# A change to a kernel

A Trainium2 kernel in raw Bass. Each change is traced through the code before it is run; then its result is given, and at the end why.

## The inputs

From the reference program:

~~~python
D_MODEL = 1024
BATCH = 1
SEQ = 512
DEPTH = 1
GRID_W = 64
MEM_LEN = 256
HEAD_DIM = 64
NA_HEADS = 8
NA_WIDTH = NA_HEADS * HEAD_DIM
CONV_WIDTH = D_MODEL - NA_WIDTH
MIX_WIDTH = NA_WIDTH + CONV_WIDTH
CONV_K = 3
NA_WIN_ROWS = 8
NA_WIN_COLS = 16
MEM_HEADS = 4
MEM_HEAD_DIM = 128
MEM_WIDTH = MEM_HEADS * MEM_HEAD_DIM
N_EXPERTS = 16
EC_CAPACITY_FACTOR = 2
EXPERT_FF = 2048
LN_EPS = 1e-5
DN_ALPHA = (2 * DEPTH) ** 0.25
DN_BETA = (8 * DEPTH) ** -0.25
kernel_name = "hybrid_na2d_shortconv_memxattn_ecmoe"
_drawn_inputs = setup_inputs
def setup_inputs(seed: int = 0) -> dict:
    key = jax.random.key(seed)
    ks = jax.random.split(key, 20)
    nrm = lambda k, shape, scale: jax.random.normal(k, shape, jnp.float32) * scale
    L = DEPTH
    return {
        "x": nrm(ks[0], (BATCH, SEQ, D_MODEL), 1.0),
        "mem": nrm(ks[1], (BATCH, MEM_LEN, D_MODEL), 1.0),
        "w_in": nrm(ks[2], (L, D_MODEL, 3 * NA_WIDTH + 3 * CONV_WIDTH), D_MODEL ** -0.5),
        "na_rpb": nrm(ks[3], (L, NA_HEADS, 2 * NA_WIN_ROWS - 1, 2 * NA_WIN_COLS - 1), 0.1),
        "conv_w": nrm(ks[4], (L, CONV_K, CONV_WIDTH), CONV_K ** -0.5),
        "w_mix_out": nrm(ks[5], (L, MIX_WIDTH, D_MODEL), MIX_WIDTH ** -0.5 * DN_BETA),
        "ln1_g": 1.0 + nrm(ks[6], (L, D_MODEL), 0.02),
        "ln1_b": nrm(ks[7], (L, D_MODEL), 0.02),
        "w_mem_q": nrm(ks[8], (L, D_MODEL, MEM_WIDTH), D_MODEL ** -0.5),
        "w_mem_k": nrm(ks[9], (L, D_MODEL, MEM_WIDTH), D_MODEL ** -0.5),
        "w_mem_v": nrm(ks[10], (L, D_MODEL, MEM_WIDTH), D_MODEL ** -0.5),
        "w_mem_out": nrm(ks[11], (L, MEM_WIDTH, D_MODEL), MEM_WIDTH ** -0.5 * DN_BETA),
        "ln2_g": 1.0 + nrm(ks[12], (L, D_MODEL), 0.02),
        "ln2_b": nrm(ks[13], (L, D_MODEL), 0.02),
        "w_router": nrm(ks[14], (L, D_MODEL, N_EXPERTS), D_MODEL ** -0.5),
        "w_exp_gate": nrm(ks[15], (L, N_EXPERTS, D_MODEL, EXPERT_FF), D_MODEL ** -0.5),
        "w_exp_up": nrm(ks[16], (L, N_EXPERTS, D_MODEL, EXPERT_FF), D_MODEL ** -0.5),
        "w_exp_down": nrm(ks[17], (L, N_EXPERTS, EXPERT_FF, D_MODEL), EXPERT_FF ** -0.5 * DN_BETA),
        "ln3_g": 1.0 + nrm(ks[18], (L, D_MODEL), 0.02),
        "ln3_b": nrm(ks[19], (L, D_MODEL), 0.02),
    }
def setup_inputs(seed=0):
    import zlib
    import numpy as np
    out = dict(_drawn_inputs(seed))
    spreads = {}
    factors = {'na_rpb': 8.0,
     'ln1_b': 2.804,
     'ln3_g': 24.741,
     'ln3_b': 24.153,
     'ln2_g': 2.678,
     'ln2_b': 3.719}
    for name, (base, spread) in spreads.items():
        noise = np.random.default_rng([zlib.crc32(name.encode()), seed]).standard_normal(out[name].shape)
        drawn = base * np.exp(spread * noise) if base else spread * noise
        out[name] = __import__('jax').numpy.asarray(drawn.astype(out[name].dtype))
    for name, factor in factors.items():
        out[name] = (out[name] * factor).astype(out[name].dtype)
    return out
~~~

## The kernel

This version passes the check below. Parts that the changes do not touch are left out, as marked.

~~~python
from contextlib import ExitStack
import concourse.bass as bass
import numpy as np
from concourse import mybir
F32 = mybir.dt.float32
F32R = mybir.dt.float32r
ALU = mybir.AluOpType
ACT = mybir.ActivationFunctionType
AX = mybir.AxisListType.X
P = 128
D, S, M = 1024, 512, 256
KT, TT, MT = D // P, S // P, M // P
GRID_W, ROWS = 64, S // 64
# ... lines 14 to 16 left out
MH = 4
E, CAP, FF = 16, 64, 2048
PAIRS = E // 2
ALPHA = float(2 ** 0.25)
EPS = 1e-5
FMIN = float(np.finfo(np.float32).min)
SLOT = 4096
SLOTS = 8
FIRST = 3
EXTRA = 8
EXTRAS = 2
CPE = 12
# ... lines 29 to 32 left out
C_ID, C_TRI, C_ONE, C_RANK, C_MASK = 0, 128, 256, 384, 448
C_N = C_MASK + 3 * 2 * 16
def shape_constants():
# ... lines 36 to 43 left out
    for kind, g in enumerate((0, 1, 3)):
# ... lines 45 to 60 left out
PIECES = 24
PIECE_CHUNK = [c for c in (0, 1, 2, 5, 6, 7) for _ in range(4)]
PIECE_PJ = list(range(12)) + list(range(PJ_C, PJ_OUT))
OUT_K = (4, 6, 0, 2)
OUT_ORDER = [(k + 4) % KT for k in range(KT)]
POOL_GROUPS, DVE_GROUPS = (0, 1, 4, 5), (2, 3, 6, 7)
# ... lines 67 to 74 stand in the diff
        def sb(name, *shape):
            return ctx.enter_context(nc.sbuf_tensor(name, [P, *shape], F32))
        def sem(name):
            return ctx.enter_context(nc.semaphore(name))
        ring = sb("ring", SLOTS * SLOT)
        res = sb("res", TT, D)
        xT = sb("xT", KT, S)
        yt = sb("yt", SLOT)
        work = sb("work", 6 * 512)
        kv = sb("kv", 2048)
        ln = sb("ln", 2, D)
# ... lines 86 to 88 left out
        stat = sb("stat", 96)
        def parts(name, tensor, at, *shape):
            return nc.alloc_sbuf_tensor_at(name, [P, *shape], F32R, offset=nc.lookup_mloc(tensor).addr + 4 * at)
# ... lines 92 to 94 left out
        y_hi = parts("y_hi", yt, 0, KT, S)
# ... lines 96 to 98 left out
        o_hi = parts("o_hi", yt, 2048, MH, S)
        o_lo = parts("o_lo", xT, 0, MH, S)
        mo_w = [parts("mo_hi", ring, SLOT, MH, D), parts("mo_lo", ring, 2 * SLOT, MH, D)]
# ... lines 102 to 107 left out
        mem_tok = yt[:, 0:2048].rearrange("p (t d) -> p t d", t=MT)
        rpb_win = ln[:, :, :].rearrange("p a d -> p (a d)").rearrange("p (h n) -> p h n", h=NAH)
        taps_out = yt[:, 2048:4096].rearrange("p (m t) -> p m t", m=4)
        cq = yt[:, 0:2048].rearrange("p (h t) -> p h t", h=MH)
# ... lines 112 to 115 left out
        vm = kv[:, 1024:2048].rearrange("p (a n) -> p a n", a=MT)
        ident = cst[:, C_ID:C_ID + P]
        y_acc = xT[:, :, :].rearrange("p k t -> p (k t)").rearrange("p (t d) -> p t d", t=TT)
        xeT = yt[:, 0:1024].rearrange("p (k n) -> p k n", k=KT)
        hidT = yt[:, 1024:1536].rearrange("p (s n) -> p s n", s=4)
        ye = yt[:, 1536:2560]
# ... lines 122 to 127 stand in the diff
        gate = kv[:, 64:128].rearrange("p (i t e) -> p i t e", i=PAIRS, t=TT)
        aff = kv[:, 128:192].rearrange("p (t e) -> p t e", t=TT)
        mask_tok = kv[:, 192:256].rearrange("p (t e) -> p t e", t=TT)
        afft, chosen, top8 = work[0:E, 0:512], work[0:E, 512:1024], work[0:E, 1024:1032]
        nmax = [stat[:, 2 * b:2 * b + 2] for b in range(2)]
        ssum = [stat[:, 4 + 2 * b:6 + 2 * b] for b in range(2)]
        rsum = [stat[:, 8 + 2 * b:10 + 2 * b] for b in range(2)]
        bn = stat[:, 12:24].rearrange("p (a n) -> p a n", a=2)
        mv = stat[:, 24:26]
        var_eps = stat[:, 26:27]
# ... lines 138 to 153 stand in the diff
        x_in = [sem(f"x_in{t}") for t in range(TT)]
        q_in = [sem(f"q_in{m}") for m in range(4)]
        ident_in, mem_in, cst_in, small_in = (sem(n) for n in ("ident_in", "mem_in", "cst_in", "small_in"))
        half_set = sem("half_set")
        rpb_padded, rpb_in = sem("rpb_padded"), sem("rpb_in")
        ln_in = sem("ln_in")
        pre_in = {s: sem(f"pre_in{s}") for s in sorted(set(PRE_SLOT))}
        x_turned, x_hi_kept, x_lo_kept = (sem(n) for n in ("x_turned", "x_hi_kept", "x_lo_kept"))
        hi_split, lo_split = sem("hi_split"), sem("lo_split")
        out_hi, out_lo_pool, out_lo_dve = sem("out_hi"), sem("out_lo_pool"), sem("out_lo_dve")
        mq_hi_split, mq_lo_split = sem("mq_hi_split"), sem("mq_lo_split")
        mo_hi_split, mo_lo_split, mem_hi = sem("mo_hi_split"), sem("mo_lo_split"), sem("mem_hi")
        att_hi, conv_gated, conv_hi, x1_hi = (sem(n) for n in ("att_hi", "conv_gated", "conv_hi", "x1_hi"))
        exp_in = [sem(f"exp_in{s}") for s in range(SLOTS)]
        extra_in = [sem(f"extra_in{n}") for n in range(EXTRAS)]
        half_in, y_started = sem("half_in"), sem("y_started")
        exp_used = sem("exp_used")
        turned = sem("turned")
        turn_kept = [sem(f"turn_kept{b}") for b in range(2)]
        projected = sem("projected")
        proj_kept = [sem(f"proj_kept{b}") for b in range(2)]
        scored = sem("scored")
        scores_kept = [sem(f"scores_kept{b}") for b in range(2)]
        pv_done = sem("pv_done")
        att_kept = [sem(f"att_kept{b}") for b in range(2)]
        zeroed, maxed, exped, probs_ready = (sem(n) for n in ("zeroed", "maxed", "exped", "probs_ready"))
        var_ready, gained, rstd_ready, normed, scaled, shifted, summed = (
            sem(n) for n in ("var_ready", "gained", "rstd_ready", "normed", "scaled", "shifted", "summed"))
        vec = sem("vec")
        logits_done, lmaxed, lexped, aff_ready, chosen_ready, ranked = (
            sem(n) for n in ("logits_done", "lmaxed", "lexped", "aff_ready", "chosen_ready", "ranked"))
        half_picked, picked, mixed, mix_kept = (sem(n) for n in ("half_picked", "picked", "mixed", "mix_kept"))
# ... lines 186 to 191 stand in the diff
        pre_src = [cols512(win, 0), cols512(win, 1), cols512(win, 2), cols512(w_mem_k[0], 0), cols512(w_mem_v[0], 0),
                   cols512(win, 4), cols512(win, 5), cols512(win, 3), cols512(wmo, 0), cols512(wmo, 1),
                   cols512(w_mem_q[0], 0), w_mem_out[0].rearrange("(k p) n -> p k n", p=P)]
        def pre_chunk(c):
            s = ring[:, PRE_SLOT[c] * SLOT:(PRE_SLOT[c] + 1) * SLOT]
# ... lines 197 to 206 left out
        def exp_slot(j, first):
            return (j + FIRST - (0 if first and j < EXTRA else EXTRAS)) % SLOTS
        def exp_chunk(j, first):
            if first and j == EXTRA:
                return xT[:, :, :].rearrange("p k t -> p (k t)").rearrange("p (k n) -> p k n", k=4)
            s = exp_slot(j, first)
            return ring[:, s * SLOT:(s + 1) * SLOT].rearrange("p (k n) -> p k n", k=4)
        scattered = [(0, slice(0, 1024), work[:, 2048:3072]), (1, slice(0, 1024), ye), (2, slice(0, 1024), kv[:, 1024:2048]),
                     (3, slice(0, 512), yt[:, 2560:3072]), (3, slice(512, 1024), kv[:, 512:1024])]
        def exp_rhs(j, first, k, c):
# ... lines 217 to 228 left out
        def _(sp):
            def load_pre(c):
                sp.dma_start(pre_chunk(c), pre_src[c]).then_inc(pre_in[PRE_SLOT[c]], 16)
            def load_exp(j, pair=0, first=True):
                landed = extra_in[0] if first and j == EXTRA else exp_in[exp_slot(j, first)]
                if j == CPP - 1:
                    for h, semaphore in enumerate((half_in, landed)):
# ... lines 236 to 238 left out
                sp.dma_start(exp_chunk(j, first), exp_src(pair, j)).then_inc(landed, 16)
            sp.dma_start(cst[:, 0:C_TRI], consts[:, 0:C_TRI]).then_inc(ident_in, 16)
            for t in range(TT):
                sp.dma_start(res[:, t, :], x[0, P * t:P * t + P, :]).then_inc(x_in[t], 16)
            for m in range(4):
                sp.dma_start(raw_piece(m), pre_src[0][:, :, P * m:P * m + P]).then_inc(q_in[m], 16)
            load_pre(1)
            load_pre(2)
            sp.wait_ge(lo_split, 4)
            load_pre(CH_MK)
            sp.wait_ge(lo_split, 8)
            load_pre(CH_MV)
            sp.wait_ge(lo_split, 12)
            load_pre(5)
            sp.wait_ge(projected, PJ_MV)
            load_pre(6)
            sp.wait_ge(projected, PJ_C)
            load_pre(7)
            for c, done in ((CH_OUT, 16), (CH_OUT + 1, 20)):
                sp.wait_ge(lo_split, done)
                load_pre(c)
            sp.wait_ge(projected, PJ_OUT)
            load_pre(CH_MQ)
            sp.wait_ge(projected, PJ_MQ)
            load_pre(CH_MO)
            sp.wait_ge(mq_lo_split, MQ_GROUPS)
            load_exp(0)
            load_exp(1)
            sp.wait_ge(mo_lo_split, MO_GROUPS)
            load_exp(2)
            sp.wait_ge(projected, PJ_MO)
            for m in range(3, 6):
                load_exp(m)
            sp.wait_ge(projected, PJ_MO + 8)
            load_exp(6)
            load_exp(7)
            sp.wait_ge(logits_done, 1)
            load_exp(EXTRA)
            for row, cols, room in scattered:
                sp.dma_start(room, exp_src(0, EXTRA + 1)[:, row, cols]).then_inc(extra_in[1], 16)
            for j in range(EXTRA + EXTRAS, CPP):
                first_lot = j < EXTRA + EXTRAS + SLOTS
                sp.wait_ge(exp_used, j - SLOTS + 1 - (EXTRAS if first_lot else 0))
                load_exp(j)
            with sp.Fori(1, PAIRS) as i:
# ... lines 284 to 294 stand in the diff
        def _(pool):
            nc.gpsimd.memset(neg_half, -0.5).then_inc(half_set, 1)
            for p in range(PIECES):
                pool.wait_ge(hi_split, p + 1)
                nc.gpsimd.tensor_tensor(piece[:, p % 2, 1, :, :], raw_piece(p), piece[:, p % 2, 0, :, :].bitcast(F32),
# ... lines 300 to 328 stand in the diff
                    pool.wait_ge(mq_hi_split, g + 1)
                    nc.gpsimd.tensor_tensor(mq_w[1][:, k, :], pre_chunk(CH_MQ)[:, k, :], mq_w[0][:, k, :].bitcast(F32),
                                            ALU.subtract).then_inc(mq_lo_split, 1)
                if n == TT - 1:
                    for h in range(MO_GROUPS):
# ... lines 334 to 339 stand in the diff
                act.dma_start(ln[:, 0, :], g.to_broadcast([P, D])).then_inc(ln_in, 16)
                act.dma_start(ln[:, 1, :], b.to_broadcast([P, D])).then_inc(ln_in, 16)
            def load_small():
                act.dma_start(mem_tok, mem[0].rearrange("(t p) d -> p t d", p=P)).then_inc(mem_in, 16)
                act.dma_start(cst[:, C_TRI:], consts[:, C_TRI:]).then_inc(cst_in, 16)
# ... lines 345 to 353 left out
            def load_bias():
                act.wait_ge(rpb_padded, 48)
                for r in range(ROWS):
                    src = bass.AP(rpb_pad.tensor, RPB_C * r, [[1, 16], [RPB_R * RPB_C, NAH], [1, seg]])
                    act.dma_start(rpb_win[16 * r:16 * r + 16, :, 0:seg], src).then_inc(rpb_in, 16)
            def split(p):
# ... lines 360 to 365 left out
                nc.scalar.activation(piece[:, p % 2, 0, :, :], raw_piece(p), ACT.Copy).then_inc(hi_split, 1)
# ... lines 367 to 370 left out
            def keep_proj(n, dst, width=512):
                act.wait_ge(projected, n + 1)
                nc.scalar.activation(dst, pj[n % 2][:, 0:width], ACT.Copy).then_inc(proj_kept[n % 2], 1)
            for n in range(2 * TT):
                t, a = divmod(n, 2)
                act.wait_ge(x_turned, n + 1)
                nc.scalar.activation(x_hi[:, 4 * a:4 * a + 4, P * t:P * t + P],
                                     px[n % 4][:, :].rearrange("p (a b) -> p a b", a=4), ACT.Copy).then_inc(x_hi_kept, 1)
# ... lines 379 to 381 left out
            for n in range(4):
# ... lines 383 to 386 left out
                for j in range(2):
                    h = slice(64 * j, 64 * j + 64)
                    last = nc.scalar.activation(qz[h, 2 * n + j, :].rearrange("p (g r c) -> p g r c", g=4, r=ROWS),
                                                pj[n % 2][h, :].rearrange("p (r g c) -> p g r c", r=ROWS, g=4),
                                                ACT.Copy, scale=NAD ** -0.5)
                last.then_inc(proj_kept[n % 2], 1)
# ... lines 393 to 398 left out
            for m in range(4):
# ... lines 400 to 406 left out
                nc.scalar.activation(uT[:, m, P:S].rearrange("p (a r x) -> p a r x", a=3, r=ROWS),
                                     src[:, :].rearrange("p (r c) -> p r c", r=ROWS)[:, :, 8:56]
                                     .rearrange("p r (a x) -> p a r x", a=3), ACT.Copy).then_inc(proj_kept[n % 2], 1)
# ... lines 410 to 416 left out
            def split_out(g):
                raw, hi, _ = out_group(g)
                nc.scalar.activation(hi, raw, ACT.Copy).then_inc(out_hi, 1)
            for u in range(NU):
# ... lines 421 to 423 left out
                for j in range(2):
                    nc.scalar.activation(pr[u % 2][:, j, :], sc[u % 2][:, j, :], ACT.Exp, bias=nmax[u % 2][:, j:j + 1],
                                         accum_out=ssum[u % 2][:, j:j + 1]).then_inc(exped, 1)
                if 4 <= u < NU - 2:
                    split(10 + u)
                for n in FILL[u]:
# ... lines 430 to 435 left out
                    elif n >= PJ_B:
                        act.wait_ge(conv_gated, n - PJ_B + 1)
                        nc.scalar.activation(y_hi[:, 4 + n - PJ_B, :], pj[n % 2][:, :], ACT.Copy).then_inc(conv_hi, 1)
# ... lines 439 to 461 left out
            for g in range(MQ_GROUPS):
                k = slice(2 * g, 2 * g + 2)
                nc.scalar.activation(mq_w[0][:, k, :], pre_chunk(CH_MQ)[:, k, :], ACT.Copy).then_inc(mq_hi_split, 1)
            def keep_x1(t):
                for a in range(2):
                    n = TN_X1 + 2 * t + a
                    act.wait_ge(turned, n + 1)
                    nc.scalar.activation(x_hi[:, 4 * a:4 * a + 4, P * t:P * t + P],
                                         pt[n % 2][:, :].rearrange("p (a b) -> p a b", a=4), ACT.Copy).then_inc(x1_hi, 1)
            def mem_exp(v):
# ... lines 472 to 474 left out
                for j in range(2):
                    nc.scalar.activation(pr[b][:, j, :], ps[b][:, M * j:M * j + M], ACT.Exp,
                                         bias=nmax[b][:, j:j + 1], scale=float(P) ** -0.5,
                                         accum_out=ssum[b][:, j:j + 1]).then_inc(exped, 1)
# ... lines 479 to 492 left out
            for h in range(MH):
                keep_proj(PJ_MQ + 4 + h, cq[:, h, 256:512], 256)
                nc.scalar.activation(mo_w[0][:, h, :], pre_chunk(CH_MO)[:, h, :], ACT.Copy).then_inc(mo_hi_split, 1)
            act.wait_ge(normed, TT)
# ... lines 497 to 505 left out
            keep_mem(MU - 1)
            for n in range(2 * TT - 1):
                t, a = divmod(n, 2)
                keep_turn(TN_X2 + n, xT[:, 4 * a:4 * a + 4, P * t:P * t + P])
            act.wait_ge(normed, 2 * TT)
# ... lines 511 to 517 stand in the diff
                        nc.scalar.activation(silu[g], bank[2 * g][:, :], ACT.Silu).then_inc(silu_done, 1)
                    for g in range(2):
                        act.wait_ge(hid_turned, i * 4 + (2 * e + g + 1))
# ... lines 521 to 543 stand in the diff
                if n >= 2:
                    pe.wait_ge(turn_kept[n % 2], n // 2)
                for a, (src, rows, cols) in enumerate(blocks):
                    mm = nc.tensor.transpose(pt[n % 2][0:cols, a * P:a * P + rows], src, ident[0:rows, 0:rows])
                mm.then_inc(turned, 1)
            def project(n, k, lhs, rhs, width=512):
                if n >= 2:
                    pe.wait_ge(proj_kept[n % 2], n // 2)
                for c in range(k):
                    mm = nc.tensor.matmul(pj[n % 2][:, 0:width], lhs(c), rhs(c), start=c == 0, stop=c == k - 1)
                mm.then_inc(projected, 1)
            def from_x(p):
# ... lines 556 to 565 left out
                for k in range(KT):
                    mm = nc.tensor.matmul(pj[n % 2][:, :], lo[:, k, :], x_hi[:, k, :], start=False, stop=k == KT - 1)
                mm.then_inc(projected, 1)
# ... lines 569 to 572 left out
            for t in range(TT):
                pe.wait_ge(x_in[t], 16)
                for a in range(2):
# ... lines 576 to 578 left out
                    for k in range(4):
                        mm = nc.tensor.transpose(px[n % 4][:, P * k:P * k + P],
                                                 res[:, t, P * (4 * a + k):P * (4 * a + k) + P], ident)
                    mm.then_inc(x_turned, 1)
# ... lines 583 to 608 left out
            def na_scores(u):
# ... lines 610 to 615 left out
                for j in range(2):
                    q = qz[:, 2 * hp + j, P * g:P * g + P]
                    for a in range(2):
                        mm = nc.tensor.matmul(ps[u % 2][:, M * j + P * a:M * j + P * a + P], q,
                                              key_tokens(kT[:, hp, :], (g + a) % 4), start=True, stop=True)
                mm.then_inc(scored, 1)
            def na_pv(u):
# ... lines 623 to 629 left out
                for j in range(2):
                    for a in range(2):
                        v = vp[:, (g + a) % 4, NAD * (2 * hp + j):NAD * (2 * hp + j) + NAD]
                        mm = nc.tensor.matmul(pv[hp % 2][64 * j:64 * j + 64, P * g:P * g + P], v,
# ... lines 634 to 646 left out
            def mix_out(t):
                for c in range(2):
                    n = PJ_OUT + 2 * t + c
                    pe.wait_ge(proj_kept[n % 2], n // 2)
                    for i, k in enumerate(OUT_ORDER):
# ... lines 652 to 665 left out
                        mm = nc.tensor.matmul(acc, yl, w[:, 0, k % 4, :], start=False, stop=i == KT - 1)
# ... lines 667 to 671 left out
            def mem_q(half):
                turns_kept(TN_X1 + 4 * half + 3)
                for h in range(MH):
                    n = PJ_MQ + 4 * half + h
                    pe.wait_ge(proj_kept[n % 2], n // 2)
                    for k in range(KT):
# ... lines 678 to 682 left out
                        mm = nc.tensor.matmul(acc, wl, xh, start=False, stop=k == KT - 1)
# ... lines 684 to 697 left out
            def mem_scores(v):
# ... lines 699 to 706 left out
                for j in range(2):
                    h = 2 * hp + j
                    mm = nc.tensor.matmul(ps[v % 2][:, M * j:M * j + M], cq[:, h, P * t:P * t + P], kmT[:, h, :],
                                          start=True, stop=True)
                mm.then_inc(scored, 1)
            def mem_pv(v):
# ... lines 713 to 716 left out
                for j in range(2):
                    for a in range(2):
                        mm = nc.tensor.matmul(pv[v % 2][:, P * j:P * j + P], vm[:, a, P * (2 * hp + j):P * (2 * hp + j) + P],
                                              prT[v % 2][:, 2 * j + a, :], start=a == 0, stop=a == 1)
                mm.then_inc(pv_done, 1)
            def mem_out(t):
# ... lines 723 to 726 left out
                for c in range(2):
                    n = PJ_MO + 2 * t + c
                    pe.wait_ge(proj_kept[n % 2], n // 2)
                    for h in range(MH):
# ... lines 731 to 735 left out
                        mm = nc.tensor.matmul(acc, ol, wh, start=False, stop=h == MH - 1)
                    mm.then_inc(projected, 1)
# ... lines 738 to 755 left out
            for t in range(TT):
# ... lines 757 to 759 left out
                for k in range(KT):
                    mm = nc.tensor.matmul(ps[0][:, E * t:E * t + E], xT[:, k, P * t:P * t + P], wr[:, k, :],
                                          start=k == 0, stop=k == KT - 1)
            mm.then_inc(logits_done, 1)
# ... lines 764 to 769 left out
            for back in range(TT):
                lhs = cst[:, C_ONE:C_ONE + P] if back else cst[:, C_TRI:C_TRI + P]
                mm = nc.tensor.matmul(ps[1][:, E * back:TT * E], lhs, flat_mask[:, 0:(TT - back) * E],
                                      start=back == 0, stop=back == TT - 1)
            mm.then_inc(ranked, 1)
            def gather(k0, k1):
                for k in range(k0, k1):
                    for t in range(TT):
                        mm = nc.tensor.matmul(pv[k // 4][:, P * (k % 4):P * (k % 4) + P], res[:, t, P * k:P * k + P],
                                              pick[:, t].rearrange("p e n -> p (e n)"), start=t == 0, stop=t == TT - 1)
                if k1 % 4 == 0:
                    mm.then_inc(mixed, 1)
            def expert_in(i, j, first):
                if first and EXTRA <= j < EXTRA + EXTRAS:
                    pe.wait_ge(extra_in[j - EXTRA], 16 * (1 if j == EXTRA else len(scattered)))
                elif first and j < EXTRA:
# ... lines 786 to 798 stand in the diff
                                                     ident)
                        mm.then_inc(mixed, 1)
                    for g in range(2):
                        if not first or e:
                            pe.wait_ge(hid_ready, i * 4 + (2 * e + g - 1))
                        for n in range(4):
                            j = CPE * e + 4 * g + n
                            if j == 0:
                                pe.wait_ge(mix_kept, i * MIX + 2)
                            if j == 1:
                                gather(5, 8)
                            if j == 2:
                                pe.wait_ge(mix_kept, i * MIX + 3)
                            expert_in(i, j, first)
                            for k in range(4):
                                kk = 4 * (n // 2) + k
                                for c in range(2):
                                    mm = nc.tensor.matmul(bank[2 * g + n % 2][64 * c:64 * c + 64, :],
# ... lines 817 to 830 stand in the diff
                                pe.wait_ge(half_in, i * 16 + 16)
                            else:
                                expert_in(i, j, first)
                            for s in range(4):
                                if j == CPP - 1 and s == 2:
                                    expert_in(i, j, first)
                                for n in range(2):
                                    mm = nc.tensor.matmul(bank[5][64 * n:64 * n + 64, :], hidT[:, s, 64 * c:64 * c + 64],
# ... lines 839 to 844 stand in the diff
                        pe.wait_ge(ye_kept, i * 4 + (3 + c))
                    pe.wait_ge(mix_kept, i * MIX + (c + 3 if c else 4))
                    mm = nc.tensor.matmul(pv[(c + 1) % 2][:, :], scat[:, t, :], ye[:, 512 * n:512 * n + 512],
# ... lines 848 to 855 stand in the diff
            def link(ins):
                links[0] += 1
                ins.then_inc(vec, 1)
                dve.wait_ge(vec, links[0])
            def keep_turn(n, dst):
# ... lines 861 to 864 left out
            for n in range(2 * TT):
# ... lines 866 to 868 left out
                nc.vector.tensor_tensor(x_lo[:, 4 * a:4 * a + 4, P * t:P * t + P],
                                        px[n % 4][:, :].rearrange("p (a b) -> p a b", a=4), hi, ALU.subtract)\
# ... lines 871 to 873 left out
            def window(u, a):
                hp, g = divmod(u, 4)
                v = rpb_win[:, 2 * hp, (ROWS - 1) * RPB_C + 31 - BIAS_AT[KIND[g]][a]:]
                return bass.AP(v.tensor, v.offset, [list(v.ap[0]), [BSEG, 2], [-RPB_C, ROWS], [-1, 16]])
            def col_mask(u, a):
                v = cst[:, C_MASK + 32 * KIND[u % 4] + 16 * a:]
                return bass.AP(v.tensor, v.offset, [list(v.ap[0]), [0, 2], [0, ROWS], [1, 16]])
            def by_chunk(v, a):
                return v.rearrange("p (j a r x) -> p j a r x", j=2, a=2, r=ROWS)[:, :, a]
            def normalise(u):
# ... lines 884 to 886 left out
                for j in range(2):
                    last = nc.vector.tensor_scalar(pr[b][:, j, :], pr[b][:, j, :], rsum[b][:, j:j + 1], None, ALU.mult)
                last.then_inc(probs_ready, 1)
# ... lines 890 to 905 left out
            for u in range(NU):
# ... lines 907 to 911 left out
                for a in range(2):
                    last = nc.vector.tensor_tensor(by_chunk(flat, a), by_chunk(ps[b][:, :], a), window(u, a), ALU.add)
                last.then_inc(scores_kept[b], 1)
                dve.wait_ge(scores_kept[b], u // 2 + 1)
                for a in range(2):
                    last = nc.vector.tensor_tensor(by_chunk(flat, a), by_chunk(flat, a), col_mask(u, a), ALU.add)
# ... lines 918 to 941 left out
            for g in DVE_GROUPS:
                raw, hi, lo = out_group(g)
                dve.wait_ge(out_hi, g + 1)
                nc.vector.tensor_tensor(lo, raw, hi.bitcast(F32), ALU.subtract).then_inc(out_lo_dve, 1)
                if g == 3:
                    att_low(3)
            def norm(buf, t, nth):
# ... lines 949 to 953 left out
                row = buf[:, t, :]
                nc.vector.scalar_tensor_tensor(row, row, mv[:, 0:1], ln[:, 0, :], ALU.subtract, ALU.mult).then_inc(gained, 1)
                dve.wait_ge(gained, nth + 1)
                dve.wait_ge(rstd_ready, nth + 1)
                nc.vector.scalar_tensor_tensor(row, row, rstd(t), ln[:, 1, :], ALU.mult, ALU.add).then_inc(normed, 1)
# ... lines 959 to 981 left out
            def mem_max(v):
# ... lines 983 to 986 left out
                nc.vector.tensor_scalar(nmax[b], nmax[b], float(P) ** -0.5, None, ALU.mult).then_inc(maxed, 1)
            mem_max(0)
            mem_max(1)
            def mem_low(v):
# ... lines 991 to 993 left out
                nc.vector.tensor_tensor(o_lo[at], pv[v % 2][:, 0:256].rearrange("p (j n) -> p j n", j=2),
                                        o_hi[at].bitcast(F32), ALU.subtract).then_inc(att_kept[v % 2], 1)
# ... lines 996 to 1021 left out
            link(nc.vector.tensor_reduce(lmax, lg, AX, ALU.max))
            nc.vector.tensor_tensor(aff, lg, per_tile(lmax), ALU.subtract).then_inc(lmaxed, 1)
            dve.wait_ge(lexped, 1)
            link(nc.vector.tensor_reduce(lsum, aff, AX, ALU.add))
            link(nc.vector.reciprocal(lrec, lsum))
            nc.vector.tensor_tensor(aff, aff, per_tile(lrec), ALU.mult).then_inc(aff_ready, 1)
            dve.wait_ge(aff_ready, 1)
            nc.vector.tensor_copy(gate.rearrange("p i t e -> p t i e"), aff.rearrange("p t (i e) -> p t i e", e=2))\
                .then_inc(mix_kept, 1)
# ... lines 1031 to 1033 left out
            for _ in range(CAP // 8):
                link(nc.vector.max(top8, afft))
                link(nc.vector.match_replace(afft, top8, afft, -1.0))
            nc.vector.tensor_scalar(chosen, afft, 0.0, None, ALU.is_lt).then_inc(chosen_ready, 1)
            dve.wait_ge(turned, TN_MASK + 1)
            nc.vector.tensor_copy(mask_tok, pt[TN_MASK % 2][:, :].rearrange("p (t n) -> p t n", t=TT)[:, :, 0:E])\
                .then_inc(turn_kept[TN_MASK % 2], 1)
            dve.wait_ge(ranked, 1)
            dve.wait_ge(turn_kept[TN_MASK % 2], TN_MASK // 2 + 1)
            link(nc.vector.tensor_tensor(rank.rearrange("p i t e -> p t i e"),
                                         ps[1][:, 0:TT * E].rearrange("p (t i e) -> p t i e", t=TT, e=2),
# ... lines 1045 to 1100 stand in the diff
    out = np.empty((E, CPE, P, 4, 1024), np.float32)
    for n in range(8):
        w = (gate, up)[n % 2][0].reshape(E, 2, 4, P, 2, 1024)
        out[:, n] = w[:, n % 4 // 2, :, :, n // 4].transpose(0, 2, 1, 3)
    out[:, 8:] = down[0].reshape(E, 4, 4, P, D).transpose(0, 1, 3, 2, 4)
    return out.reshape(E * CPE, P, SLOT)
def kernel(**inputs):
# ... lines 1108 to 1111 left out
    laid = {
        "w_exp": expert_chunks(*(np.asarray(inputs[f"w_exp_{w}"]) for w in ("gate", "up", "down"))),
# ... lines 1114 to 1123 left out
    args.append(nc.dram_tensor("out_0", [1, S, D], F32, kind="ExternalOutput").ap())
# ... lines 1125 to 1127 left out
~~~

## The check

Each version is built for the chip and then run in the instruction-level simulator with its race detector on. The run must end, and the outputs must be finite and agree with the reference within bounds. A version can fail by a data race, a semaphore race, a deadlock, NaN or inf, wrong values, a read of memory that it has not written, or a refusal by the build. The simulator fills memory that was never written with NaN and refuses most reads of bytes that still belong to an earlier tile.

## Change 1, to the kernel above

~~~diff
--- before.py
+++ after.py
@@ -67,8 +67,11 @@
 OUT_SLOT = ((1, 2), (4, 5))
 MQ_GROUPS = 4
 MO_GROUPS = MH
-STAT_TILES, SCALED_TILES = 3, 2
 MIX = 3 + 8
+LAST = PAIRS - 1
+TILE_BANKS = (3, 0, 1, 2)
+SUM_TILES = (1, 3)
+STORE_ORDER = (0, 2, 1, 3)
 def build(nc, x, mem, w_in, na_rpb, conv_w, w_mix_out, ln1_g, ln1_b, w_mem_q, w_mem_k, w_mem_v, w_mem_out,
           ln2_g, ln2_b, w_router, experts, ln3_g, ln3_b, consts, out):
     with ExitStack() as ctx:
@@ -122,6 +125,8 @@
         scat = yt[:, 2560:3072].rearrange("p (t n) -> p t n", t=TT)
         pick = yt[:, 3072:3584].rearrange("p (t e n) -> p t e n", t=TT, e=2)
         pick_g = yt[:, 3584:4096].rearrange("p (t e n) -> p t e n", t=TT, e=2)
+        last_scat = [scat, yt[:, 3072:3584].rearrange("p (t n) -> p t n", t=TT)]
+        last_y = [ye[:, 512 * e:512 * e + 512] for e in range(2)]
         silu = [work[:, 512 * b:512 * b + 512] for b in range(2)]
         hid = [work[:, 1024 + 512 * b:1536 + 512 * b] for b in range(2)]
         rank = kv[:, 0:64].rearrange("p (i t e) -> p i t e", i=PAIRS, t=TT)
@@ -138,16 +143,20 @@
         neg_half = stat[:, 28:29]
         def rstd(t):
             return stat[:, 44 + t:45 + t]
+        def last_var(t):
+            return stat[:, 60 + t:61 + t]
         def minus_mean(t):
             return stat[:, 48 + t:49 + t]
+        def tile_psum(t):
+            return two[TILE_BANKS[t]][:, :, :].rearrange("p a n -> p (a n)")
         def row_sq(t):
             return stat[:, 53 + t:54 + t]
-        row_sum = stat[:, 52:53]
         junk = work[:, 0:D]
         lmax = stat[:, 32:36]
         lsum = stat[:, 36:40]
         lrec = stat[:, 40:44]
-        bank = [ctx.enter_context(nc.psum_tensor(f"bank{n}", [P, 512], F32)) for n in range(8)]
+        two = [ctx.enter_context(nc.psum_tensor(f"bank{n}", [P, 2, 512], F32)) for n in range(4)]
+        bank = [two[n // 2][:, n % 2, :] for n in range(8)]
         pj, ps, pt, pv = bank[0:2], bank[2:4], bank[4:6], bank[6:8]
         px = pt + pv
         rpb_pad = nc.dram_tensor("rpb_pad", [RPB_N + 2 * RPB_PAD], F32, kind="Internal").ap()
@@ -186,6 +195,11 @@
         silu_done, hid_ready, hid_turned, hidT_kept, ye_kept = (
             sem(n) for n in ("silu_done", "hid_ready", "hid_turned", "hidT_kept", "ye_kept"))
         stored = sem("stored")
+        centred = sem("centred")
+        last_rstd = [sem(f"last_rstd{t}") for t in range(TT)]
+        var_summed, gained_pool, last_gained = sem("var_summed"), sem("gained_pool"), sem("last_gained")
+        scat_turned, scat_kept, last_ye, last_mixed, last_kept, tile_done = (
+            sem(n) for n in ("scat_turned", "scat_kept", "last_ye", "last_mixed", "last_kept", "tile_done"))
         def cols512(w, n):
             return w.rearrange("(k p) n -> p k n", p=P)[:, :, 512 * n:512 * n + 512]
         win, wmo = w_in[0], w_mix_out[0]
@@ -284,11 +298,8 @@
                 for j in range(CPP):
                     sp.wait_ge(exp_used, i * CPP + (j - SLOTS + 1))
                     load_exp(j, i, first=False)
-            for t in (0, 2, 1, 3):
-                if t < SCALED_TILES:
-                    sp.wait_ge(shifted, t + 1)
-                else:
-                    sp.wait_ge(normed, 2 * TT + t - SCALED_TILES + 1)
+            for n, t in enumerate(STORE_ORDER):
+                sp.wait_ge(normed, 2 * TT + n + 1)
                 sp.dma_start(out[0, P * t:P * t + P, :], y_acc[:, t, :]).then_inc(stored, 16)
             sp.wait_ge(stored, 16 * TT)
         @block.gpsimd
@@ -300,29 +311,22 @@
                                         ALU.subtract).then_inc(lo_split, 1)
             pool.wait_ge(half_set, 1)
             def inverse_std(n):
-                if 0 <= n - 2 * TT < STAT_TILES:
-                    pool.wait_ge(summed, 3 * (n - 2 * TT) + 3)
-                    pool.wait_ge(rstd_ready, n)
-                    nc.gpsimd.tensor_scalar(var_eps, row_sq(n - 2 * TT), 1.0 / D, EPS, ALU.mult, ALU.add).then_inc(var_ready, 1)
                 pool.wait_ge(var_ready, n + 1)
                 nc.gpsimd.tensor_tensor(rstd(n % TT), var_eps, neg_half, ALU.pow).then_inc(rstd_ready, 1)
-            def add_b(t):
-                pool.wait_ge(scaled, t + 1)
-                y = y_acc[:, t, :]
-                nc.gpsimd.tensor_tensor(y, y, ln[:, 1, :], ALU.add).then_inc(shifted, 1)
+            def last_inverse_std(n):
+                t = STORE_ORDER[n]
+                if t in SUM_TILES:
+                    pool.wait_ge(summed, 3 * SUM_TILES.index(t) + 3)
+                    nc.gpsimd.tensor_scalar(last_var(t), row_sq(t), 1.0 / D, EPS, ALU.mult, ALU.add).then_inc(var_summed, 1)
+                    pool.wait_ge(var_summed, SUM_TILES.index(t) + 1)
+                else:
+                    pool.wait_ge(var_ready, 2 * TT + t // 2 + 1)
+                nc.gpsimd.tensor_tensor(rstd(t), last_var(t), neg_half, ALU.pow).then_inc(last_rstd[t], 1)
             for g in POOL_GROUPS:
                 raw, hi, lo = out_group(g)
                 pool.wait_ge(out_hi, g + 1)
                 nc.gpsimd.tensor_tensor(lo, raw, hi.bitcast(F32), ALU.subtract).then_inc(out_lo_pool, 1)
-            for n in range(3 * TT):
-                if n == 2 * TT:
-                    pool.wait_ge(exp_used, EXTRA + 1)
-                    for a in range(2):
-                        nc.gpsimd.tensor_scalar(y_acc[:, 2 * a:2 * a + 2, :], res[:, 2 * a:2 * a + 2, :], ALPHA, None,
-                                                ALU.mult).then_inc(y_started, 1)
-                if n == 3 * TT - 1:
-                    for t in range(SCALED_TILES):
-                        add_b(t)
+            for n in range(2 * TT):
                 inverse_std(n)
                 for g in range(2 * n, min(2 * n + 2, MQ_GROUPS)):
                     k = slice(2 * g, 2 * g + 2)
@@ -334,6 +338,17 @@
                         pool.wait_ge(mo_hi_split, h + 1)
                         nc.gpsimd.tensor_tensor(mo_w[1][:, h, :], pre_chunk(CH_MO)[:, h, :],
                                                 mo_w[0][:, h, :].bitcast(F32), ALU.subtract).then_inc(mo_lo_split, 1)
+            pool.wait_ge(exp_used, EXTRA + 1)
+            for a in range(2):
+                nc.gpsimd.tensor_scalar(y_acc[:, 2 * a:2 * a + 2, :], res[:, 2 * a:2 * a + 2, :], ALPHA, None,
+                                        ALU.mult).then_inc(y_started, 1)
+            last_inverse_std(0)
+            last_inverse_std(2)
+            last_inverse_std(1)
+            pool.wait_ge(scaled, 1)
+            y = y_acc[:, SUM_TILES[0], :]
+            nc.gpsimd.tensor_tensor(y, y, ln[:, 0, :], ALU.mult).then_inc(gained_pool, 1)
+            last_inverse_std(3)
         @block.scalar
         def _(act):
             def load_ln(g, b):
@@ -511,7 +526,7 @@
             load_ln(ln3_g, ln3_b)
             act.wait_ge(lmaxed, 1)
             nc.scalar.activation(aff, aff, ACT.Exp).then_inc(lexped, 1)
-            with act.Fori(0, PAIRS) as i:
+            def experts(i, last=False):
                 for e in range(2):
                     for g in range(2):
                         act.wait_ge(exp_used, i * CPP + (CPE * e + 4 * g + 3))
@@ -521,23 +536,28 @@
                         nc.scalar.activation(hidT, bank[4][:, :].rearrange("p (s n) -> p s n", s=4), ACT.Copy)\
                             .then_inc(hidT_kept, 1)
                     act.wait_ge(exp_used, i * CPP + CPE * (e + 1))
+                    if last:
+                        nc.scalar.activation(last_y[e], bank[5][:, :], ACT.Copy).then_inc(last_ye, 1)
+                        continue
                     for n in range(2):
                         nc.scalar.activation(ye[64 * e:64 * e + 64, 512 * n:512 * n + 512],
                                              bank[5][64 * n:64 * n + 64, :], ACT.Copy).then_inc(ye_kept, 1)
-            for t in range(STAT_TILES):
-                act.wait_ge(mix_kept, PAIRS * MIX + 1 - 2 * (TT - 1 - t))
-                if t:
-                    act.wait_ge(summed, 3 * t)
-                nc.scalar.activation(junk, y_acc[:, t, :], ACT.Copy, accum_out=row_sum).then_inc(summed, 1)
-                act.wait_ge(summed, 3 * t + 1)
-                nc.scalar.activation(minus_mean(t), row_sum, ACT.Copy, scale=-1.0 / D).then_inc(summed, 1)
-                act.wait_ge(summed, 3 * t + 2)
-                nc.scalar.activation(junk, y_acc[:, t, :], ACT.Square, bias=minus_mean(t), accum_out=row_sq(t))\
-                    .then_inc(summed, 1)
-            for t in range(SCALED_TILES):
-                act.wait_ge(gained, 2 * TT + t + 1)
-                act.wait_ge(rstd_ready, 2 * TT + t + 1)
-                nc.scalar.activation(y_acc[:, t, :], y_acc[:, t, :], ACT.Copy, scale=rstd(t)).then_inc(scaled, 1)
+            with act.Fori(0, LAST) as i:
+                experts(i)
+            experts(LAST, last=True)
+            for n, t in enumerate(SUM_TILES):
+                act.wait_ge(tile_done, t + 1)
+                if n:
+                    act.wait_ge(summed, 3 * n)
+                nc.scalar.activation(junk, tile_psum(t), ACT.Copy, scale=-1.0 / D, accum_out=minus_mean(t)).then_inc(summed, 1)
+                act.wait_ge(summed, 3 * n + 1)
+                nc.scalar.activation(junk, tile_psum(t), ACT.Square, bias=minus_mean(t), accum_out=row_sq(t))\
+                    .then_inc(summed, 2)
+                if n == 0:
+                    nc.scalar.activation(y_acc[:, t, :], tile_psum(t), ACT.Identity, bias=minus_mean(t)).then_inc(centred, 1)
+                    act.wait_ge(centred, 1)
+                    act.wait_ge(last_rstd[t], 1)
+                    nc.scalar.activation(y_acc[:, t, :], y_acc[:, t, :], ACT.Copy, scale=rstd(t)).then_inc(scaled, 1)
         @block.tensor
         def _(pe):
             def turn(n, blocks):
@@ -786,13 +806,27 @@
                     pe.wait_ge(exp_in[exp_slot(j, first)], 16)
                 else:
                     pe.wait_ge(exp_in[exp_slot(j, first)], i * (16 * CPP // SLOTS) + 16 * ((j - EXTRA - EXTRAS) // SLOTS + 2))
-            def pair(i, first):
+            def turn_scat(e):
+                pe.wait_ge(picked, PAIRS + e)
+                for t in range(TT):
+                    mm = nc.tensor.transpose(pv[e][:, P * t:P * t + P], pick_g[:, t].rearrange("p e n -> p (e n)"), ident)
+                mm.then_inc(scat_turned, 1)
+            def last_scatter(e, t, to, start):
+                for n in range(2):
+                    h = slice(64 * n, 64 * n + 64)
+                    mm = nc.tensor.matmul(to[n], last_scat[e][h, t, :], last_y[e][h, :], start=start, stop=True)
+                return mm
+            def start_tile(t, halves=(0, 1)):
+                for n in halves:
+                    nc.tensor.matmul(two[TILE_BANKS[t]][:, n, :], ident, y_acc[:, t, 512 * n:512 * n + 512],
+                                     start=True, stop=False)
+            def pair(i, first=False, last=False):
                 pe.wait_ge(half_picked, i + 1)
                 pe.wait_ge(mix_kept, i * MIX + 1)
                 gather(0, 4)
                 gather(4, 5)
                 for e in range(2):
-                    if e:
+                    if e and not last:
                         pe.wait_ge(picked, i + 1)
                         for t in range(TT):
                             mm = nc.tensor.transpose(pv[0][:, P * t:P * t + P], pick_g[:, t].rearrange("p e n -> p (e n)"),
@@ -817,14 +851,32 @@
                                                           xeT[:, kk, 64 * e:64 * e + 64],
                                                           exp_rhs(j, first, k, c), start=kk == 0, stop=kk == KT - 1)
                             mm.then_inc(exp_used, 1)
-                    if e:
+                            if last and j == 2:
+                                turn_scat(0)
+                            if last and j == 6:
+                                turn_scat(1)
+                            if last and e and g == 0:
+                                if n == 0:
+                                    pe.wait_ge(last_ye, 1)
+                                    pe.wait_ge(scat_kept, 2)
+                                else:
+                                    pe.wait_ge(last_kept, 2 * n)
+                                last_scatter(0, n, pv, start=True).then_inc(last_mixed, 1)
+                            if last and j == CPE + 5:
+                                pe.wait_ge(last_kept, 2 * TT)
+                                start_tile(0)
+                    if e and not last:
                         pe.wait_ge(ye_kept, i * 4 + 2)
                     for g in range(2):
                         pe.wait_ge(hid_ready, i * 4 + (2 * e + g + 1))
                         for s in range(4):
                             mm = nc.tensor.transpose(bank[4][:, P * s:P * s + P], hid[g][:, P * s:P * s + P], ident)
                         mm.then_inc(hid_turned, 1)
+                        if last and e:
+                            start_tile(g + 1)
                         pe.wait_ge(hidT_kept, i * 4 + (2 * e + g + 1))
+                        if last and e and g:
+                            start_tile(3, (0,))
                         for c in range(2):
                             j = CPE * e + 8 + 2 * g + c
                             if j == CPP - 1:
@@ -839,6 +891,13 @@
                                                           exp_rhs(j, first, s, n),
                                                           start=(g, c, s) == (0, 0, 0), stop=(g, c, s) == (1, 1, 3))
                             mm.then_inc(exp_used, 1)
+                if last:
+                    pe.wait_ge(last_ye, 2)
+                    for t in range(TT):
+                        if t == TT - 1:
+                            start_tile(t, (1,))
+                        last_scatter(1, t, [bank[2 * TILE_BANKS[t] + n] for n in range(2)], start=False).then_inc(tile_done, 1)
+                    return
                 for c in range(2 * TT):
                     t, n = divmod(c, 2)
                     if c < 2:
@@ -848,8 +907,9 @@
                                           start=True, stop=True)
                     mm.then_inc(mixed, 1)
             pair(0, first=True)
-            with pe.Fori(1, PAIRS) as i:
-                pair(i, first=False)
+            with pe.Fori(1, LAST) as i:
+                pair(i)
+            pair(LAST, last=True)
         @block.vector
         def _(dve):
             links = [0]
@@ -1045,56 +1105,88 @@
                                          mask_tok.rearrange("p t (i e) -> p t i e", e=2), ALU.mult))
             ranks = cst[:, C_RANK:C_RANK + CAP]
             ranks = bass.AP(ranks.tensor, ranks.offset, [list(ranks.ap[0]), [0, 2 * TT], [1, CAP]])
-            with dve.Fori(0, PAIRS) as i:
+            def experts(i, last=False):
                 def by_slot(a):
                     v = a[:, bass.ds(i, 1)]
                     return bass.AP(v.tensor, v.offset, [list(v.ap[0]), [1, 2 * TT], [0, CAP]])
+                def gated_twice(e):
+                    v, w = pick[:, :, e:e + 1, :], gate[:, LAST, :, e:e + 1]
+                    nc.vector.tensor_tensor(
+                        pick_g, bass.AP(v.tensor, v.offset, [list(v.ap[0]), [2 * CAP, TT], [0, 2], [1, CAP]]),
+                        bass.AP(w.tensor, w.offset, [list(w.ap[0]), [2, TT], [0, 2], [0, CAP]]), ALU.mult).then_inc(picked, 1)
+                def keep_scat(e):
+                    dve.wait_ge(scat_turned, e + 1)
+                    nc.vector.tensor_copy(last_scat[e], pv[e][:, :].rearrange("p (t n) -> p t n", t=TT)).then_inc(scat_kept, 1)
+                def add_last(t):
+                    dve.wait_ge(last_mixed, t + 1)
+                    for n in range(2):
+                        y = y_acc[:, t, 512 * n:512 * n + 512]
+                        nc.vector.tensor_tensor(y, pv[n][:, :], y, ALU.add).then_inc(last_kept, 1)
                 one = pick.rearrange("p t e n -> p (t e) n")
                 one_g = pick_g.rearrange("p t e n -> p (t e) n")
                 dve.wait_ge(mix_kept, i * MIX + 1)
                 nc.vector.tensor_tensor(one, ranks, by_slot(rank), ALU.is_equal).then_inc(half_picked, 1)
                 dve.wait_ge(half_picked, i + 1)
-                nc.vector.tensor_tensor(one_g, one, by_slot(gate), ALU.mult).then_inc(picked, 1)
+                if last:
+                    gated_twice(0)
+                else:
+                    nc.vector.tensor_tensor(one_g, one, by_slot(gate), ALU.mult).then_inc(picked, 1)
                 for a in range(2):
                     dve.wait_ge(mixed, i * MIX + (a + 1))
                     nc.vector.tensor_copy(xeT[:, 4 * a:4 * a + 4, :], pv[a][:, :].rearrange("p (k n) -> p k n", k=4))\
                         .then_inc(mix_kept, 1)
+                if last:
+                    keep_scat(0)
+                    gated_twice(1)
                 for e in range(2):
-                    if e:
+                    if e and last:
+                        keep_scat(1)
+                        dve.wait_ge(y_started, 2)
+                    elif e:
                         dve.wait_ge(mixed, i * MIX + 3)
                         nc.vector.tensor_copy(scat, pv[0][:, :].rearrange("p (t n) -> p t n", t=TT)).then_inc(mix_kept, 1)
                     for g in range(2):
+                        if e and last and g == 0:
+                            for t in range(3):
+                                add_last(t)
                         dve.wait_ge(exp_used, i * CPP + (CPE * e + 4 * g + 4))
                         dve.wait_ge(silu_done, i * 4 + (2 * e + g + 1))
                         nc.vector.tensor_tensor(hid[g], bank[2 * g + 1][:, :], silu[g], ALU.mult).then_inc(hid_ready, 1)
+                        if e and last and g == 0:
+                            add_last(3)
+                if last:
+                    return
                 dve.wait_ge(y_started, 2)
                 for c in range(2 * TT):
                     t, n = divmod(c, 2)
                     dve.wait_ge(mixed, i * MIX + (c + 4))
                     y = y_acc[:, t, 512 * n:512 * n + 512]
                     nc.vector.tensor_tensor(y, pv[(c + 1) % 2][:, :], y, ALU.add).then_inc(mix_kept, 1)
-            dve.wait_ge(mix_kept, PAIRS * MIX + 1)
-            for t in range(TT):
-                row, n = y_acc[:, t, :], 2 * TT + t
-                if t >= STAT_TILES:
-                    for a in range(2):
-                        last = nc.vector.bn_stats(bn[:, a, :], y_acc[:, t, 512 * a:512 * a + 512])
-                    link(last)
-                    link(nc.vector.bn_aggr(mv, bn.rearrange("p a n -> p (a n)")))
-                    dve.wait_ge(rstd_ready, n)
-                    nc.vector.tensor_scalar(var_eps, mv[:, 1:2], EPS, None, ALU.add).then_inc(var_ready, 1)
-                    dve.wait_ge(ln_in, 32 * 3)
-                    nc.vector.scalar_tensor_tensor(row, row, mv[:, 0:1], ln[:, 0, :], ALU.subtract, ALU.mult)\
-                        .then_inc(gained, 1)
-                else:
-                    dve.wait_ge(summed, 3 * t + 3)
-                    dve.wait_ge(ln_in, 32 * 3)
-                    nc.vector.scalar_tensor_tensor(row, row, minus_mean(t), ln[:, 0, :], ALU.add, ALU.mult)\
-                        .then_inc(gained, 1)
-                if t >= SCALED_TILES:
-                    dve.wait_ge(gained, n + 1)
-                    dve.wait_ge(rstd_ready, n + 1)
-                    nc.vector.scalar_tensor_tensor(row, row, rstd(t), ln[:, 1, :], ALU.mult, ALU.add).then_inc(normed, 1)
+            with dve.Fori(0, LAST) as i:
+                experts(i)
+            experts(LAST, last=True)
+            dve.wait_ge(ln_in, 32 * 3)
+            def shift(t):
+                row = y_acc[:, t, :]
+                dve.wait_ge(last_rstd[t], 1)
+                nc.vector.scalar_tensor_tensor(row, row, rstd(t), ln[:, 1, :], ALU.mult, ALU.add).then_inc(normed, 1)
+            for n, t in enumerate((0, 2)):
+                dve.wait_ge(tile_done, t + 1)
+                for a in range(2):
+                    last = nc.vector.bn_stats(bn[:, a, :], two[TILE_BANKS[t]][:, a, :])
+                link(last)
+                link(nc.vector.bn_aggr(mv, bn.rearrange("p a n -> p (a n)")))
+                nc.vector.tensor_scalar(last_var(t), mv[:, 1:2], EPS, None, ALU.add).then_inc(var_ready, 1)
+                link(nc.vector.scalar_tensor_tensor(y_acc[:, t, :], tile_psum(t), mv[:, 0:1], ln[:, 0, :],
+                                                    ALU.subtract, ALU.mult))
+                shift(t)
+            dve.wait_ge(tile_done, TT)
+            dve.wait_ge(summed, 6)
+            link(nc.vector.scalar_tensor_tensor(y_acc[:, 3, :], tile_psum(3), minus_mean(3), ln[:, 0, :], ALU.add, ALU.mult))
+            dve.wait_ge(gained_pool, 1)
+            row = y_acc[:, SUM_TILES[0], :]
+            nc.vector.tensor_tensor(row, row, ln[:, 1, :], ALU.add).then_inc(normed, 1)
+            shift(3)
 _INS = ["x", "mem", "w_in", "na_rpb", "conv_w", "w_mix_out", "ln1_g", "ln1_b", "w_mem_q", "w_mem_k", "w_mem_v",
         "w_mem_out", "ln2_g", "ln2_b", "w_router", "w_exp", "ln3_g", "ln3_b"]
 def expert_chunks(gate, up, down):
~~~

### Trace

1. Hunks in order.
- Constants: `STAT_TILES` and `SCALED_TILES` go; `LAST`=7, `TILE_BANKS`=(3,0,1,2), `SUM_TILES`=(1,3), `STORE_ORDER`=(0,2,1,3) arrive.
- `last_scat` = `scat` and yt 3072:3584 (the bytes of `pick`); `last_y` = halves of `ye`.
- `last_var` = stat 60..63; `tile_psum`; `row_sum` removed; PSUM is now four [P,2,512] tensors with `bank[n]` as a view.
- New semaphores.
- SP: stores wait on `normed` in `STORE_ORDER`.
- Pool: `last_inverse_std`, the gain multiply of tile 1, `y_started` moved after the loop.
- ACT: `experts`, last pair apart, sums from PSUM.
- PE: `turn_scat`, `last_scatter`, `start_tile`, last pair apart.
- DVE: last pair apart, new final norm.

2. PSUM space and views. Four tensors of 4 KiB per partition make 16 KiB, the same full eight banks. `bank[n]` is `two[n // 2][:, n % 2, :]`, a 2-D [P,512] view, so `bank[2 * g][:, :]` and the slices of `pv` keep their meaning. Each matmul output is 512 fp32 within one bank. `tile_psum(t)` spans two banks, but only ACT and DVE read it; the Trainium skill's advanced details allow one instruction to read several PSUM banks. `def experts` shadows the parameter `experts` only inside each engine function.

3. Counts entering the last pair. `mix_kept` is 1 + 7*11 = 78 and `mixed` is 77. `pair(7)` waits for 78. The gathers raise `mixed` to 78 and 79; DVE waits for 78 and 79 and raises `mix_kept` to 79 and 80. PE waits for 79 at j=0 and 80 at j=2. Both fit. `picked` is 7; `gated_twice(0)` gives 8 and `gated_twice(1)` gives 9, matching `pe.wait_ge(picked, PAIRS + e)`.

4. Does `gated_twice` build the right matrix? `pick` has steps 128 (t), 64 (e), 1; the AP `[2*CAP, TT],[0,2],[1,CAP]` repeats expert e twice. `gate` has steps 8, 2, 1; `[2,TT],[0,2],[0,CAP]` takes the gate of pair 7, expert e, per tile. The transpose puts the same scatter matrix in partitions 0:64 and 64:128. `bank[5]` holds output half n in partitions 64n:64n+64, so `last_scat[e][h, t, :]` with `last_y[e][h, :]` contracts 64 slots into columns 512n onward. Correct.

5. Are the scatter buffers overwritten early? `gated_twice(1)` overwrites `pick_g` after `keep_scat(0)`, which waited for `scat_turned` 1, so the first transposes have read it. `last_scat[1]` overwrites `pick`: the gathers finished by `mixed` 79, and `gated_twice(1)` finished because `scat_turned` 2 follows `picked` 9. PE writes `pv[0]` at j=2 after `mix_kept` 79 and `pv[1]` at j=6 after 80, when the `xeT` copies had emptied them. Closed.

6. Expert 0's scatter, run by hand. After j=12 PE waits for `last_ye` 1 and `scat_kept` 2, then writes banks 6 and 7 (`last_mixed` 1). `add_last(0)` raises `last_kept` to 2; n=1 waits for 2, n=2 for 4, n=3 for 6. After j=15 DVE forms `hid[0]` and then does `add_last(3)`, giving 8. PE waits for 8 only at j=17. `hid[0]` needs `exp_used` 7*24+16, already reached when j=15 completes, so no cycle. `y_started` 2 depends only on the early `exp_used` 9. The skipped `ye_kept` wait before reusing bank 5 is replaced by `last_ye` 1, met earlier in PE order.

7. Who still reads the banks that `start_tile` claims? Tile 0 takes banks 6,7 after `last_kept` 8. Tile 1 takes 0,1 after `hid_ready` 28+3=31, implying the `silu` and `hid[0]` reads ended. Tile 2 takes 2,3 after 32. Tile 3 half 0 takes bank 4 after `hidT_kept` 32; half 1 takes bank 5 after `last_ye` 2. `y_acc` was finished by `last_kept` 8 in every case. The identity matmul starts each group over all 128 partitions; nothing else writes that bank before `last_scatter(1, ...)` with `start=False`.

8. Could two row tiles collide in one bank? The PSUM page forbids concurrent writes from different row tiles into one bank. n=0 uses rows 0:64 into the even bank, n=1 rows 64:128 into the odd one. The preceding identity matmul uses all rows, so it shares row groups with either and does not run as a disjoint tile. MATMULs complete in program order, so `tile_done` on n=1 covers n=0.

9. ACT tail. Tile 1: `Copy` with scale -1/D accumulates -mean into stat 49, `summed` 1; `Square` with that bias puts the sum of squares in stat 54 and raises `summed` by 2 to 3; `Identity` writes the centred row. Tile 3 waits for 3, makes 4, waits for 4, makes 6. Pool waits for 3 and 6. Is `.then_inc(summed, 2)` legal on a compute instruction? The skill overview says compute semaphores increment by 1. No printed line shows a builder check or another compute increment above 1, so this stays a residual risk. `junk` covers both `silu` buffers, whose readers ended before `hid_ready` 32, ahead of `tile_done`.

10. Pool and waits. Its order is t=0 (`var_ready` 9), t=1 (`summed` 3), t=2 (`var_ready` 10), `scaled` 1, multiply, t=3 (`summed` 6). ACT needs `last_rstd[1]`, which needs DVE's tile 0 variance and ACT's own `summed` 3, issued earlier. DVE's `shift(2)` needs Pool's third item, which needs nothing later from DVE. DVE then waits for `summed` 6, produced after `scaled`; `gained_pool` follows it too. No cycle. Pool reads `ln[:, 0, :]` with no `ln_in` wait of its own: race? DVE waits for `ln_in` 96 before it can raise `var_ready` to 9, and Pool has waited for 9. Closed.

11. DVE tail. `bn_stats`, `bn_aggr` and the centred row are linked, so `mv` and `y_acc` are complete before use and before tile 2 overwrites `mv`. The first operand is PSUM, `ln` is SBUF, so there is one PSUM tensor input. While ACT reads banks 0,1, DVE reads 6,7 or 2,3; tile 3 in banks 4,5 is read by DVE only after `summed` 6, when ACT is done. PE's later writes hit other banks. stat 44..47, 48..51, 54, 56 and 60..63 are disjoint. Tile 1 becomes ((x-mean)*rstd*g)+b, as required. `normed` goes 9, 10, 11, 12 for tiles 0, 2, 1, 3, matching the stores.

12. Weighing. No race, cycle or wrong index was found. The riskiest new access is `start_tile` on banks still in use by the experts, closed by `hid_ready`, `hidT_kept` and `last_ye`; the increment of 2 is the remaining doubt, as a build matter. The forecast is that the version passes.

Verdict before the run: it passes the check (chance of passing: 84 in 100).

### Result

The version passed the check. It also gave the right result on a Trainium2 chip.

## Why change 1 passed

A near version failed with a data race:

~~~text
PsumBankConflict: PSUM bank conflict (core 0): DVE READ(bank2) and the earlier Activation READ(bank2) both use PSUM bank 4, partitions 0-31, and nothing orders them: the earlier instruction is Activation instruction #319 and engine DVE is only synchronized with Activation instructions through #318.
Prior Instruction I-1010 : ACT Activation out=[dt.float32@work_set:[[3072, 128], [1, 1024]], dt.float32@stat_set+56:[[96, 128], [1, 1]]] in=[dt.float32@bank2_set:[[1024, 128], [1, 1024]], dt.float32@stat_set+51:[[96, 128], [1, 1]], 1, 0] func=ActivationFunctionType.Square  update:S[summed]+=2
[cut]
~~~

From that version to this one:

~~~diff
--- before.py
+++ after.py
@@ -1182,5 +1182,5 @@
                 shift(t)
             dve.wait_ge(tile_done, TT)
-            dve.wait_ge(summed, 4)
+            dve.wait_ge(summed, 6)
             link(nc.vector.scalar_tensor_tensor(y_acc[:, 3, :], tile_psum(3), minus_mean(3), ln[:, 0, :], ALU.add, ALU.mult))
             dve.wait_ge(gained_pool, 1)
~~~

The rule is in the message and the PSUM skill page: ACT and DVE may not use one PSUM bank and quadrant unordered, even when both only read.

The tightest place is tile 3. `TILE_BANKS[3]` is 2, so `tile_psum(3)` covers banks 4 and 5. ACT reads it twice: `Copy` raises `summed` from 3 to 4, and `Square`, with `.then_inc(summed, 2)`, raises it to 6. DVE then reads the same banks in the last `scalar_tensor_tensor`.

`dve.wait_ge(summed, 6)` holds that read until `Square` has completed. The near version waited for 4, which covers only `Copy` and `minus_mean(3)`, a data dependency that was itself satisfied. The message names ACT's `Square` with `update:S[summed]+=2`, bias at `stat_set+51` (`minus_mean(3)`, 48+3) and accumulator at `stat_set+56` (`row_sq(3)`, 53+3), against DVE's read of `bank2`, bank 4. DVE was synchronised only through ACT #318, one instruction short.

The other final reads are apart: ACT takes banks 0 and 1 for tile 1, and DVE takes 6, 7 and 2, 3 for tiles 0 and 2.

The trace in hindsight. The forecast was right. Step 11 decided it: tile 3 is "read by DVE only after `summed` 6, when ACT is done", resting on step 9's count 3, 4, 6. Step 2 is false in "Each matmul output is 512 fp32": `gather` writes 128 columns at a time, so 512 is the maximum here; its one-bank conclusion stands. Step 6's 7*24 uses `CPP`, whose assignment is left out. Step 8's claim that shared row groups keep the tiles apart is an inference, though the n=0 and n=1 matmuls use different banks anyway. The pass settles step 9's doubt: an increment of 2 on an ACT instruction builds and runs, and the chip result was right as well.

To carry over. When statistics move to direct reads of PSUM by two engines, check that the second engine waits for the first one's last read of that bank, not merely for the value it needs, since two reads also conflict.
